# A change to a kernel

A Trainium2 kernel in raw Bass. Each change is traced through the code before it is run; then its result is given, and at the end why.

## The inputs

From the reference program:

~~~python
D_MODEL = 1024
BATCH = 1
SEQ = 2048
DEPTH = 1
CHUNK = 64
HEAD_DIM = 64
ROPE_THETA = 10000.0
EPS = 1e-6
MASK_VALUE = -1e30
BRANCH_W = D_MODEL // 2
N_BRANCH = 3
SWA_HEADS = BRANCH_W // HEAD_DIM
SWA_KV_HEADS = 2
SWA_WINDOW = 128
SWA_WIN_CHUNKS = SWA_WINDOW // CHUNK
DSA_HEADS = BRANCH_W // HEAD_DIM
IDX_HEADS = 4
IDX_DIM = 64
DSA_TOPK_MAX = 256
DSA_QBLOCK = 128
MEM_LEN = 256
MEM_HEADS = 4
MEM_HEAD_DIM = BRANCH_W // MEM_HEADS
A_Q = SWA_HEADS * HEAD_DIM
A_KV = SWA_KV_HEADS * HEAD_DIM
B_Q = DSA_HEADS * HEAD_DIM
B_KV = HEAD_DIM
B_QI = IDX_HEADS * IDX_DIM
B_KI = IDX_DIM
B_WI = IDX_HEADS
C_Q = MEM_HEADS * MEM_HEAD_DIM
GATE_COLS = N_BRANCH * D_MODEL
SPLIT_SIZES = (A_Q, A_KV, A_KV, BRANCH_W,
               B_Q, B_KV, B_KV, B_QI, B_KI, B_WI, BRANCH_W,
               C_Q, BRANCH_W,
               GATE_COLS)
IN_COLS = sum(SPLIT_SIZES)
kernel_name = "hybrid_swa_sink_dsa_memxattn_gated"
_drawn_inputs = setup_inputs
def setup_inputs(seed: int = 0) -> dict:
    key = jax.random.key(seed)
    ks = jax.random.split(key, 12)
    x = jax.random.normal(ks[0], (BATCH, SEQ, D_MODEL), jnp.float32)
    mem = jax.random.normal(ks[1], (BATCH, MEM_LEN, D_MODEL), jnp.float32)
    offsets = jax.random.randint(ks[2], (BATCH, 1), 0, 16, dtype=jnp.int32) * CHUNK
    positions = (jnp.arange(SEQ, dtype=jnp.int32)[None, :] + offsets).astype(jnp.int32)
    g_in = 1.0 + 0.02 * jax.random.normal(ks[3], (DEPTH, D_MODEL), jnp.float32)
    w_in = jax.random.normal(ks[4], (DEPTH, D_MODEL, IN_COLS), jnp.float32) * D_MODEL ** -0.5
    attn_sinks = 0.5 * jax.random.normal(ks[5], (DEPTH, SWA_HEADS), jnp.float32)
    g_mem = 1.0 + 0.02 * jax.random.normal(ks[6], (DEPTH, D_MODEL), jnp.float32)
    w_mem_kv = jax.random.normal(ks[7], (DEPTH, D_MODEL, 2 * BRANCH_W), jnp.float32) * D_MODEL ** -0.5
    w_branch = jax.random.normal(ks[8], (DEPTH, N_BRANCH, BRANCH_W, D_MODEL), jnp.float32) * BRANCH_W ** -0.5
    w_out = jax.random.normal(ks[9], (DEPTH, D_MODEL, D_MODEL), jnp.float32) * D_MODEL ** -0.5
    g_final = 1.0 + 0.02 * jax.random.normal(ks[10], (D_MODEL,), jnp.float32)
    return {'x': x, 'mem': mem, 'positions': positions, 'g_in': g_in, 'w_in': w_in,
            'attn_sinks': attn_sinks, 'g_mem': g_mem, 'w_mem_kv': w_mem_kv,
            'w_branch': w_branch, 'w_out': w_out, 'g_final': g_final}
def setup_inputs(seed=0):
    import zlib
    import numpy as np
    out = dict(_drawn_inputs(seed))
    spreads = {}
    factors = {'g_in': 8.0, 'attn_sinks': 8.0, 'g_mem': 8.0, 'g_final': 2.922}
    for name, (base, spread) in spreads.items():
        noise = np.random.default_rng([zlib.crc32(name.encode()), seed]).standard_normal(out[name].shape)
        drawn = base * np.exp(spread * noise) if base else spread * noise
        out[name] = __import__('jax').numpy.asarray(drawn.astype(out[name].dtype))
    for name, factor in factors.items():
        out[name] = (out[name] * factor).astype(out[name].dtype)
    return out
~~~

## The kernel

This version passes the check below. Parts that the changes do not touch are left out, as marked.

~~~python
from contextlib import ExitStack
import numpy as np
import concourse.bass as bass
from concourse import mybir
F32, F32R, I32 = mybir.dt.float32, mybir.dt.float32r, mybir.dt.int32
ALU = mybir.AluOpType
ACT = mybir.ActivationFunctionType
AX = mybir.AxisListType
P = 128
D, SEQ, MEM = 1024, 2048, 256
KC = D // P
BW = D // 2
BC = BW // P
T = 512
NG = SEQ // T
NT = T // P
CHUNK, HD = 64, 64
TOPK = 256
EPS = 1e-6
# ... lines 20 to 28 stand in the diff
                 first=None, keys=None, chunks=None, groups=None, items=None, parts=None, unit=None,
                 wt=None, u=None, evac=None, used=None, f=None, x=None, y=None, k=None, a=None, tr=None,
                 p=None, before=None, turn_r=None):
        self.kind = kind
        self.role, self.source, self.src, self.which, self.branch, self.g = role, source, src, which, branch, g
        self.i, self.h, self.m, self.tt, self.of, self.col = i, h, m, tt, of, col
        self.kc, self.width, self.moving, self.n_tok, self.first, self.keys = kc, width, moving, n_tok, first, keys
        self.chunks, self.groups, self.items, self.parts, self.unit, self.wt = chunks, groups, items, parts, unit, wt
        self.u, self.evac, self.used, self.f, self.x, self.y = u, evac, used, f, x, y
# ... lines 38 to 44 stand in the diff
    def take(name, k=1):
        n[name] += k
        return n[name] - k
# ... lines 48 to 50 left out
    def unit(role, src, col, kc=KC, width=P, moving="h", n_tok=T, **more):
        st = Step("unit", role=role, src=src, col=col, kc=kc, width=width, moving=moving,
                  n_tok=n_tok, wt=take("wt"), u=take("u"), **more)
        freed(pj_freed, "act", "pj")
        st.evac = pj_freed[-1][1]
        if role in ("kv", "qi", "kiw", "q", "ak", "av", "mv"):
            st.f = take("f")
        if role in ("z", "mk", "cq", "gate"):
            st.x = take("x")
        if role == "up":
# ... lines 61 to 63 left out
            st.n = take("ups")
        steps.append(st)
        return st
# ... lines 67 to 72 stand in the diff
            if k >= 2:
# ... lines 74 to 80 stand in the diff
                if st.role not in ("av", "mv"):
                    st.k = take("k")
                steps.append(Step("turn", unit=st, tr=take("tr")))
# ... lines 84 to 86 left out
    def finish(g):
        steps.append(Step("finish", g=g, tr=take("tr", 2 * NT), y=last_out.y, evac=last_out.evac))
    def norm(source, g):
        steps.append(Step("norm", source=source, g=g, tr=take("tr", KC)))
# ... lines 91 to 124 stand in the diff
            for i in range(2):
                unit("gate", "w_in", GATES + which * D + (m + i) * P, m=m + i)
# ... lines 127 to 135 stand in the diff
        unit("mk", "w_mem_kv", h * P, n_tok=MEM, h=h)
# ... lines 137 to 144 stand in the diff
                ("qi", "w_in", B_QI + P, dict(g=g, i=1)),
                ("kiw", "w_in", B_KIW, dict(g=g, width=HD + 4))])
        if g:
            finish(g - 1)
# ... lines 149 to 180 stand in the diff
        steps.append(Step("split_m", g=g, x=n["x"], y=n["y"]))
        for m in range(KC):
# ... lines 183 to 185 left out
def hybrid_block(nc, x, mem, positions, g_in, w_in, attn_sinks, g_mem, w_mem_kv, w_branch, w_out,
                 g_final, out):
    steps, pj_freed, s_freed, _ = order_of_work()
# ... lines 189 to 197 left out
    with ctx:
        at = [(nc.sbuf_base + 63) // 64 * 64]
        def sb(name, shape, dt=F32, offset=None):
            size = int(np.prod(shape[1:])) * (1 if dt == mybir.dt.uint8 else 4)
            if offset is None:
                offset, at[0] = at[0], at[0] + (size + 31) // 32 * 32
            return nc.alloc_sbuf_tensor_at(name, shape, dt, offset=offset)
# ... lines 205 to 207 left out
        def sem(name):
            return ctx.enter_context(nc.semaphore(name))
        hH, hL = sb("hH", [P, KC, T], F32R), sb("hL", [P, KC, T], F32R)
        raw, wH, wL = (sb(n, [P, 2, KC, P], d) for n, d in (("raw", F32), ("wH", F32R), ("wL", F32R)))
        kA, kB, kiS = (sb(n, [P, SEQ], F32R) for n in ("kA", "kB", "kiS"))
# ... lines 213 to 215 left out
        score = sb("score", [P, NT, SEQ], offset=score_at)
# ... lines 217 to 220 left out
        ob = sb("ob", [P, KC, T], offset=merged_at)
        memkv = sb("memkv", [P, 4096], F32R, offset=merged_at)
# ... lines 223 to 228 stand in the diff
        gfin = sb("gfin", [P, D], offset=zs_at)
        qst_at = region(16384)
        qst = sb("qst", [P, 8, T], F32R, offset=qst_at)
        junk = sb("junk", [P, D], offset=qst_at)
        p_at = region(3 * SEQ * 4)
        prob = sb("prob", [P, 3, SEQ], offset=p_at)
# ... lines 235 to 239 left out
        rel = sb("rel", [P, 2, 1024], offset=p_at + 8192)
        pt_at = region(8192)
        ptH = sb("ptH", [P, 2, T], F32R, offset=pt_at)
        ptL = sb("ptL", [P, 2, T], F32R, offset=pt_at + 4096)
# ... lines 244 to 246 left out
        above = sb("above", [P, SEQ], mybir.dt.uint8, offset=above_at)
        made = sb("made", [P, P], offset=above_at)
        rsum = sb("rsum", [P, 2 * P], offset=above_at + 512)
        cos, sin = sb("cos", [P, NT, 32]), sb("sin", [P, NT, 32])
# ... lines 251 to 258 left out
        ssq, var, rstd, tmp, cnt, need = (small[:, i, :] for i in range(6))
        rden, top, den = (sb(n, [P, 2, NT]) for n in ("rden", "top", "den"))
        snk, esnk, nmx, psum = (sb(n, [P, 2, NT]) for n in ("snk", "esnk", "nmx", "psum"))
# ... lines 262 to 273 stand in the diff
            return ap.unsqueeze(2).broadcast_to([P, n, 2, HD])
        def tabled(table, n):
# ... lines 276 to 280 left out
        PJ = [ctx.enter_context(nc.psum_tensor(f"PJ{i}", [P, T], F32)) for i in range(2)]
        TR = [ctx.enter_context(nc.psum_tensor(f"TR{i}", [P, T], F32)) for i in range(2)]
        SC = [ctx.enter_context(nc.psum_tensor(f"SC{i}", [P, 1024], F32)) for i in range(2)]
# ... lines 284 to 288 left out
        S = {n: sem(n) for n in names}
# ... lines 290 to 292 left out
        units = [st for st in steps if st.kind == "unit"]
# ... lines 294 to 344 left out
        def _(pe):
            def transposes(tr, blocks, parts=False):
                if tr >= 2:
                    pe.wait_ge(S["tr_free"], tr - 1)
                for at_col, src in blocks:
                    k, m = src.shape[0], src.shape[1]
                    bank = TR[tr % 2][0:m, at_col:at_col + k]
                    if parts:
                        last = nc.tensor.transpose(bank.bitcast(F32R), src, identR[0:k, 0:k])
                    else:
                        last = nc.tensor.transpose(bank, src, identR[0:k, 0:k].bitcast(F32))
                last.then_inc(S["tr_full"], 1)
            def scores(it, branch, g, chunks=(0, 1)):
                for c, size, s in [it.chunks[i] for i in chunks if i < len(it.chunks)]:
                    wait_bank(pe, s_freed, s, "s")
# ... lines 360 to 369 stand in the diff
                            lhs, kv = qst[:, it.h, tok], it.h // 4
                            keys = slice(tt * P, tt * P + 256)
# ... lines 372 to 374 left out
                            last = nc.tensor.matmul(bank[:, o:o + 256], lhs, wkB[:, kv, keys], start=False, stop=True)
                        elif branch == "c":
# ... lines 377 to 379 left out
                            last = nc.tensor.matmul(bank[:, o:o + 256], ql, mKH[:, it.h, :], start=False, stop=True)
                    last.then_inc(S["s_full"], 1)
            def turned(it, branch, j):
                slot = held(it, branch)
                if j == 0:
                    if branch == "b":
                        pe.wait_ge(S["p_exp"], it.a + 1)
# ... lines 387 to 393 stand in the diff
            def products(it, branch, j):
                if j == 0:
                    wait_bank(pe, pj_freed, it.u, "pj")
                pe.wait_ge(S["tr_free"], it.tr + j + 1)
# ... lines 398 to 404 stand in the diff
                        col, p = slice(0, T), slice(0, T)
                    elif branch == "b":
                        v = vS[:, 4 * j + b, :, :].rearrange("p a c -> p (a c)")
                        vh, vl = v[:, 0:P], v[:, P:P + HD]
                        col = slice(0, P)
                    else:
# ... lines 411 to 417 stand in the diff
                                                stop=(last_block and i == 2), skip_group_check=True)
                last.then_inc(S["pv_done"], 1)
            pe.wait_ge(S["consts"], 1)
            for st in steps:
                if st.kind == "norm":
# ... lines 423 to 426 left out
                    pe.wait_ge(S["tr_free"], st.tr + KC)
                elif st.kind == "unit":
                    pe.wait_ge(S["lo_ready"], st.wt + 1)
# ... lines 430 to 450 left out
                elif st.kind == "restack":
# ... lines 452 to 454 left out
                    for j in range({"kv": 2, "qi": 4, "kiw": 1, "q": 2, "ak": 4}[un.role]):
                        which, h = divmod(j, nh)
                        transposes(st.tr + j, [(t * P, stack[:, which, (t * nh + h) * P:(t * nh + h + 1) * P])
                                              for t in range(NT)], parts=True)
                elif st.kind == "index":
# ... lines 460 to 469 stand in the diff
                        pe.wait_ge(S["mixed"], st.x)
                        if st.g:
                            pe.wait_ge(S["mem_in"], 16 * st.g)
                    else:
                        pe.wait_ge(S["tr_free"], st.items[0].tr)
# ... lines 475 to 494 left out
        def _(act):
# ... lines 496 to 512 left out
            def exps(it, branch, keys):
# ... lines 514 to 519 left out
                else:
                    if branch == "a":
                        nc.scalar.activation(esnk[:, it.a % 2, :], snk[:, it.a % 2, :], ACT.Exp)
                    bank = SC[it.chunks[0][2] % 2]
                    for tt in range(NT):
                        cols = slice(tt * 256, tt * 256 + 256)
                        last = nc.scalar.activation(slot[:, cols], bank[:, cols], ACT.Exp, bias=nmx[:, it.a % 2, tt:tt + 1],
                                                    scale=scale, accum_out=psum[:, it.a % 2, tt:tt + 1])
                    last.then_inc(S["p_exp"], 1)
            def turned_hi(it, j):
                tr, p = it.tr + j, it.p + j
# ... lines 531 to 537 stand in the diff
            split_hi(1)
            for st in steps:
                if st.kind == "prepare":
# ... lines 541 to 543 left out
                        act.wait_ge(S["small_in"], 64)
                    act.wait_ge(S["x_in"], 16 * n_prepared)
# ... lines 546 to 555 stand in the diff
                        act.wait_ge(S["tr_full"], st.tr + k + 1)
                        nc.scalar.activation(hH[:, k, 0:nt * P], TR[(st.tr + k) % 2][:, 0:nt * P], ACT.Copy,
                                             scale=gcol[:, 0 if st.source == "mem" else 1, k:k + 1]).then_inc(S["h_hi"], 1)
                elif st.kind == "unit":
                    if st.role == "up":
                        act.wait_ge(S["half_done"], st.n + 1)
                        nc.scalar.activation(ub[:, st.x % 2, :], PJ[st.u % 2][:, :], ACT.Copy).then_inc(S["act_pj"], 1)
                    act.wait_ge(S["tile_done"], st.wt + 1)
                    if st.wt + 2 < len(units):
                        split_hi(st.wt + 2)
                    bank = PJ[st.u % 2][0:min(st.width, P), 0:st.n_tok]
                    if st.role in ("z", "mk", "cq", "gate") and st.x >= 2:
                        act.wait_ge(S["mixed"], st.x - 1)
# ... lines 569 to 576 stand in the diff
                        nc.scalar.activation(hi, bank, ACT.Copy)
                        nc.scalar.activation(ub[:, st.x % 2, 0:st.n_tok], bank, ACT.Copy).then_inc(S["act_pj"], 1)
                    elif st.role == "z":
                        nc.scalar.activation(sg[:, st.x % 2, :], bank, ACT.Sigmoid)
                        nc.scalar.activation(ub[:, st.x % 2, :], bank, ACT.Copy).then_inc(S["act_pj"], 1)
                    elif st.role == "gate":
                        nc.scalar.activation(sg[:, st.x % 2, :], bank, ACT.Sigmoid).then_inc(S["act_pj"], 1)
                    elif st.role == "up":
                        nc.scalar.activation(ub[:, (st.x + 1) % 2, :], PJ[(st.u + 1) % 2][:, :], ACT.Copy).then_inc(S["act_pj"], 1)
                    elif st.role == "out":
# ... lines 587 to 593 stand in the diff
                        act.wait_ge(S["tr_full"], st.before)
                    nh = 1 if un.role in ("kv", "kiw") else 2
                    if un.role in ("q", "kiw"):
                        last = nc.scalar.activation(stack_view(0, nh)[:, :, 0, :], t1_heads(nh), ACT.Copy)
                    else:
                        last = nc.scalar.activation(stack_view(0, nh), twice(t1_heads(nh), NT * nh), ACT.Copy)
                    last.then_inc(S["stack_hi"], 1)
                elif st.kind == "index":
                    for tt, h, c, size, s, n in st.parts:
# ... lines 603 to 609 stand in the diff
                    ahead = 1 if b else 2
                    for it in items[:ahead]:
# ... lines 612 to 617 left out
                elif st.kind == "split_y":
                    act.wait_ge(S["dve_pj"], st.used)
                    nc.scalar.activation(ysH[:, :, :], zs[:, :, :], ACT.Copy).then_inc(S["y_hi"], 1)
                elif st.kind == "split_m":
                    act.wait_ge(S["mixed"], st.x)
# ... lines 623 to 631 left out
        def _(pool):
            done = [0]
            def link(ins):
                done[0] += 1
                ins.then_inc(S["pool_step"], 1)
                pool.wait_ge(S["pool_step"], done[0])
# ... lines 638 to 659 left out
            for st in steps:
                if st.kind == "unit":
# ... lines 662 to 667 left out
                        nc.gpsimd.tensor_tensor(mKL[:, st.h, :], b, mKH[:, st.h, :].bitcast(F32), ALU.subtract).then_inc(S["mixed"], 1)
                    elif st.role == "cq":
                        nc.gpsimd.tensor_tensor(qst[:, 4 + st.i, :], b, qst[:, st.i, :].bitcast(F32), ALU.subtract).then_inc(S["mixed"], 1)
                    elif st.role == "z":
# ... lines 672 to 675 left out
                        nc.gpsimd.tensor_tensor(zs[:, st.i, :], a, b, ALU.mult).then_inc(S["mixed"], 1)
                    elif st.role == "up":
                        for half in range(2):
                            pool.wait_ge(S["act_pj"], st.evac + half)
                            a, b = sg[:, (st.x + half) % 2, :], ub[:, (st.x + half) % 2, :]
                            sum_m = merged[:, st.m + half, :]
                            if st.first:
                                nc.gpsimd.tensor_tensor(sum_m, a, b, ALU.mult).then_inc(S["mixed"], 1)
# ... lines 684 to 690 stand in the diff
                    hi = stack_view(0, nh).bitcast(F32)
                    if un.role in ("q", "kiw"):
                        last = nc.gpsimd.tensor_tensor(stack_view(0, nh)[:, :, 1, :], t1_heads(nh), hi[:, :, 0, :], ALU.subtract)
                    else:
                        last = nc.gpsimd.tensor_tensor(stack_view(1, nh), twice(t1_heads(nh), NT * nh), hi, ALU.subtract)
                    last.then_inc(S["stack_lo"], 1)
                elif st.kind == "attention" and st.branch != "b":
                    for it in st.items:
                        pool.wait_ge(S["rden_ready"], it.n + 1)
                        pr = held(it, st.branch).rearrange("p (t c) -> p t c", t=NT)
                        nc.gpsimd.tensor_tensor(pr, pr, rden[:, it.a % 2, :].unsqueeze(2).broadcast_to([P, NT, 256]),
                                                ALU.mult).then_inc(S["p_ready_ac"], 1)
# ... lines 703 to 712 left out
        def _(dve):
            done = [0]
            def link(ins):
                done[0] += 1
                ins.then_inc(S["dve_step"], 1)
                dve.wait_ge(S["dve_step"], done[0])
# ... lines 719 to 735 left out
            def tables(g):
                full, parts = 2 * np.pi, []
# ... lines 738 to 742 left out
                link(TT(ang, at_tok, inv[:, :].unsqueeze(1).broadcast_to([P, NT, 32]), ALU.mult))
                magic = 1.5 * 2.0 ** 23
# ... lines 745 to 758 stand in the diff
                cols = bank[:, 0:NT * P].rearrange("p (t c) -> p t c", t=NT)
                nh = 1 if un.role in ("kv", "kiw") else 2
# ... lines 761 to 782 left out
            def put(tr, dst):
                dve.wait_ge(S["tr_full"], tr + 1)
                nc.vector.tensor_copy(dst, TR[tr % 2][:, :]).then_inc(S["tr_free"], 1)
            def window_values(un, tr):
# ... lines 787 to 795 left out
                TT(lo, src, hi.bitcast(F32), ALU.subtract).then_inc(S["tr_free"], 1)
            def masked(it, i):
# ... lines 798 to 805 stand in the diff
                    highest = top[:, a, 0:1]
                    if i:
                        link(TT(highest, highest, top[:, a, 1:2], ALU.max))
                    TS(nmx[:, a, 0:1], highest, -HD ** -0.5, None, ALU.mult).then_inc(S["p_sub"], 1)
            def maxima(it, branch):
                a, s = it.a % 2, it.chunks[0][2]
                dve.wait_ge(S["s_full"], s + 1)
                sc = SC[s % 2][:, :].rearrange("p (t c) -> p t c", t=NT)
                link(nc.vector.tensor_reduce(top[:, a, :], sc, AX.X, ALU.max))
                if branch == "a":
                    link(TS(top[:, a, :], top[:, a, :], HD ** -0.5, sink[:, it.h:it.h + 1], ALU.mult, ALU.max))
                    link(TS(nmx[:, a, :], top[:, a, :], -1.0, None, ALU.mult))
                    TS(snk[:, a, :], nmx[:, a, :], sink[:, it.h:it.h + 1], None, ALU.add).then_inc(S["p_sub"], 1)
                else:
                    TS(nmx[:, a, :], top[:, a, :], -P ** -0.5, None, ALU.mult).then_inc(S["p_sub"], 1)
# ... lines 821 to 826 left out
                    sums = den[:, a, :]
                nc.vector.reciprocal(rden[:, a, :], sums).then_inc(S["rden_ready"], 1)
# ... lines 829 to 835 stand in the diff
                    rows, tile, tok = slice(0, P), it.h, slice(0, T)
                else:
# ... lines 838 to 840 left out
                if branch == "b":
                    bank = PJ[it.u % 2]
                    link(nc.vector.reciprocal(rsum[0:HD, 0:P], bank[HD:P, 0:P]))
                    link(TT(rsum[rows, P:2 * P], bank[0:HD, 0:P], rsum[0:HD, 0:P], ALU.mult))
                    TT(z, z, rsum[rows, P:2 * P], ALU.mult).then_inc(S["dve_pj"], 1)
                    return
                TT(z, PJ[it.u % 2][rows, 0:tok.stop - tok.start], z, ALU.mult).then_inc(S["dve_pj"], 1)
# ... lines 848 to 882 stand in the diff
                        last = nc.vector.memset(score[half * 64:half * 64 + 64, tt, first:keys], value)
                return last
# ... lines 885 to 887 left out
            for st in steps:
                if st.kind == "prepare":
# ... lines 890 to 893 left out
                    last.then_inc(S["scaled"], 1)
# ... lines 895 to 933 left out
                elif st.kind == "index":
                    for tt, h, c, size, s, m in st.parts:
                        if st.g and (tt, h, c) == (1, 0, 0):
                            dve.wait_ge(S["store"], 16 * st.g)
                        dve.wait_ge(S["act_s"], s_freed[s][1])
                        sc, rl, wt = score[:, tt, c:c + size], rel[:, m % 2, 0:size], wi[:, tt, h:h + 1]
                        if h == 0:
                            ins = TS(sc, rl, wt, None, ALU.mult)
                        else:
# ... lines 943 to 957 stand in the diff
                                masked(items[i], c)
# ... lines 959 to 965 left out
                    for i, it in enumerate(items):
                        if branch != "b" and i + 1 < len(items):
                            reciprocals(items[i + 1], branch)
                        for j in range(it.groups):
# ... lines 970 to 975 stand in the diff
                    if branch == "a":
                        nc.vector.tensor_copy(ckA[:, :, :], wkA[:, :, T:T + P].bitcast(F32))
# ... lines 978 to 981 left out
                elif st.kind == "finish":
                    dve.wait_ge(S["rows_in"], 16 * (st.g + 1))
                    for j in range(2 * NT):
                        tt, half = divmod(j, 2)
                        dve.wait_ge(S["tr_full"], st.tr + j + 1)
                        row = rows[:, tt, half * T:(half + 1) * T]
                        TT(row, TR[(st.tr + j) % 2][:, :], row, ALU.add).then_inc(S["tr_free"], 1)
# ... lines 989 to 994 left out
def kernel(**inputs):
# ... lines 996 to 999 left out
    for name in _INS:
# ... lines 1001 to 1005 left out
        args.append(nc.dram_tensor(f"in_{name}", a.shape, mybir.dt.from_np(a.dtype), kind="ExternalInput").ap())
# ... lines 1007 to 1010 left out
~~~

## The check

Each version is built for the chip and then run in the instruction-level simulator with its race detector on. The run must end, and the outputs must be finite and agree with the reference within bounds. A version can fail by a data race, a semaphore race, a deadlock, NaN or inf, wrong values, a read of memory that it has not written, or a refusal by the build. The simulator fills memory that was never written with NaN and refuses most reads of bytes that still belong to an earlier tile.

## Change 1, to the kernel above

~~~diff
--- before.py
+++ after.py
@@ -20,9 +20,15 @@
 THETA = 10000.0
 MASKED = -1e30
 LOWEST = -3.4028234663852886e38
+PER_PAIR, PER_ITEM = 8, {"c": 2, "a": 2}
 A_Q, A_K, A_V, A_Z = 0, 512, 640, 768
 B_Q, B_KV, B_QI, B_KIW, B_Z = 1280, 1792, 1920, 2176, 2244
 C_Q, C_Z, GATES = 2756, 3268, 3780
+def admissible(g, tt):
+    return max(TOPK, g * T + (tt + 1) * P)
+def chunked(keys):
+    n = 1 if keys <= 1024 else 2
+    return [(c * (keys // n), keys // n) for c in range(n)]
 class Step:
     def __init__(self, kind, role=None, source=None, src=None, which=None, branch=None, g=None, i=None,
                  h=None, m=None, tt=None, of=None, n=None, col=None, kc=None, width=None, moving=None, n_tok=None,
@@ -38,7 +44,7 @@
         self.k, self.a, self.tr, self.p, self.before, self.turn_r, self.n = k, a, tr, p, before, turn_r, n
 def order_of_work():
     steps = []
-    n = dict(wt=0, u=0, tr=0, s=0, f=0, x=0, k=0, a=0, y=0, rel=0, p=0, stacked=0, b_items=0, ac_items=0, ups=0)
+    n = dict(wt=0, u=0, tr=0, s=0, f=0, x=0, k=0, a=0, y=0, rel=0, p=0, stacked=0, b_items=0, ac_items=0, ups=0, counted=0)
     count = dict(act_pj=0, dve_pj=0, act_s=0, dve_s=0)
     pj_freed, s_freed = [], []
     last_out = None
@@ -67,6 +73,8 @@
     def turned(specs):
         units = []
         for k in range(len(specs) + 2):
+            if k >= 2 and units[k - 2].role in ("kv", "qi", "kiw", "q", "ak"):
+                steps.append(Step("halve", unit=units[k - 2], k=units[k - 2].k, before=n["stacked"]))
             if k < len(specs):
                 role, src, col, more = specs[k]
                 units.append(unit(role, src, col, **more))
@@ -74,7 +82,7 @@
                 st = units[k - 2]
                 banks = {"kv": 2, "qi": 4, "kiw": 1, "q": 2, "ak": 4}.get(st.role, 0)
                 if banks:
-                    steps.append(Step("restack", unit=st, tr=take("tr", banks), k=st.k, before=n["stacked"]))
+                    steps.append(Step("restack", unit=st, tr=take("tr", banks), k=st.k))
                     n["stacked"] = n["tr"]
             if 1 <= k <= len(specs):
                 st = units[k - 1]
@@ -91,34 +99,35 @@
     def attention(branch, g):
         if branch == "b":
             items, keys = [(tt, h) for tt in range(NT) for h in range(8)], T * (g + 1)
-            chunks = [(c, min(1024, keys - c)) for c in range(0, keys, 1024)]
         else:
             items, keys = [(None, h) for h in range(4 if branch == "c" else 8)], 256
-            chunks = [(0, NT * 256)]
         group = Step("attention", branch=branch, g=g, keys=keys, items=[])
         group.n = min(4, 3 * SEQ // keys) if branch == "b" else 2
         for tt, h in items:
             it = Step("item", tt=tt, h=h, a=take("a"), u=take("u"), chunks=[])
             it.i = len(group.items) % group.n
-            it.keys = keys
+            it.keys, it.size = (admissible(g, tt), keys) if branch == "b" else (NT * 256, SEQ)
             freed(pj_freed, "dve", "pj")
             it.used = pj_freed[-1][1]
             it.n = take("b_items" if branch == "b" else "ac_items")
-            for c, size in chunks:
+            for c, size in chunked(it.keys):
                 it.chunks.append((c, size, take("s")))
                 if branch == "b":
                     freed(s_freed, "dve", "s")
                 else:
                     s_freed.append(("exp", it.a + 1))
-            it.groups = keys // T if branch == "b" else 2
+            it.groups = -(-it.keys // T)
             it.tr, it.p = take("tr", it.groups), take("p", it.groups)
             group.items.append(it)
+            it.parts = counted(g, PER_ITEM[branch]) if branch != "b" else None
         group.x = n["x"]
         steps.append(group)
-    bits = iter(range(31, -1, -1))
+    def counted(g, k):
+        first = n["counted"]
+        n["counted"] = min(first + k, 32 * NT)
+        return range(first, n["counted"])
     def select_bits(g, k):
-        for _ in range(k):
-            steps.append(Step("bit", g=g, keys=T * (g + 1), i=next(bits)))
+        steps.append(Step("count", g=g, parts=counted(g, k)))
     def branch(which, g):
         steps.append(Step("split_y", y=take("y"), used=count["dve_pj"]))
         for m in range(0, KC, 2):
@@ -127,9 +136,11 @@
             unit("up", "w_branch", m * P, kc=BC, width=2 * P, moving="y", m=m, which=which, y=n["y"],
                  first=(which == 2), g=g)
             if which != 1:
-                select_bits(g, 2)
+                select_bits(g, PER_PAIR)
             elif m == 2 and g + 1 < NG:
                 prepare("x", g + 1)
+            elif m == 4 and g + 1 < NG:
+                steps.append(Step("sines", g=g + 1))
     prepare("mem", 0)
     norm("mem", 0)
     for h in range(4):
@@ -137,8 +148,9 @@
     turned([("mv", "w_mem_kv", BW + h * P, dict(n_tok=MEM, h=h)) for h in range(4)])
     steps.append(Step("save_mem", x=n["x"], tr=n["tr"]))
     prepare("x", 0)
+    steps.append(Step("sines", g=0))
     for g in range(NG):
-        bits = iter(range(31, -1, -1))
+        n["counted"] = 0
         norm("x", g)
         turned([("kv", "w_in", B_KV, dict(g=g)),
                 ("qi", "w_in", B_QI, dict(g=g, i=0)),
@@ -149,32 +161,29 @@
         st = Step("index", g=g, keys=T * (g + 1), parts=[], tr=n["tr"])
         for tt in range(NT):
             for h in range(4):
-                for c in range(0, st.keys, 1024):
-                    st.parts.append((tt, h, c, min(1024, st.keys - c), take("s"), take("rel")))
+                for c, size in chunked(admissible(g, tt)):
+                    st.parts.append((tt, h, c, size, take("s"), take("rel")))
                     freed(s_freed, "act", "s")
         steps.append(st)
         for i in range(4):
             unit("z", "w_in", C_Z + i * P, i=i, g=g, y=n["y"])
-            if i % 2:
-                select_bits(g, 1)
+            select_bits(g, 2)
         for i in range(4):
             unit("cq", "w_in", C_Q + i * P, i=i)
-            if i % 2:
-                select_bits(g, 1)
+            select_bits(g, 2)
         attention("c", g)
         branch(2, g)
         for i in range(4):
             unit("z", "w_in", A_Z + i * P, i=i, g=g, y=n["y"])
-            if i % 2:
-                select_bits(g, 1)
+            select_bits(g, 2)
         turned([("ak", "w_in", A_K, dict(g=g, y=n["y"])), ("av", "w_in", A_V, dict(g=g))]
                + [("q", "w_in", A_Q + i * P, dict(g=g, i=i, of="a")) for i in range(4)])
         attention("a", g)
         branch(0, g)
         for i in range(4):
             unit("z", "w_in", B_Z + i * P, i=i, g=g, y=n["y"])
-        select_bits(g, 10)
-        steps.append(Step("select", g=g, keys=T * (g + 1)))
+        select_bits(g, 32 * NT)
+        steps.append(Step("select", g=g, x=n["x"]))
         turned([("q", "w_in", B_Q + i * P, dict(g=g, i=i, of="b")) for i in range(4)])
         attention("b", g)
         branch(1, g)
@@ -223,6 +232,7 @@
         ys_at = region(16384)
         ysH, ysL = sb("ysH", [P, BC, T], F32R, ys_at), sb("ysL", [P, BC, T], F32R, ys_at + 8192)
         wkA, wkB = (sb(n, [P, 2, P + T], F32R, ys_at + o) for n, o in (("wkA", 0), ("wkB", 5120)))
+        flags, ranks = sb("flags", [P, SEQ], F32, ys_at), sb("ranks", [P, SEQ], F32, ys_at + 8192)
         wv = sb("wv", [P, HD + (NT + 1) * 2 * P], F32R, ys_at + 10240)
         zs_at = region(8192)
         zs = sb("zs", [P, BC, T], offset=zs_at)
@@ -262,12 +272,18 @@
         bits = sb("bits", [P, 5, NT], I32)
         ubits, cand, flip, thr, gi = (bits[:, i, :] for i in range(5))
         assert at[0] <= nc.sbuf_usable_end, at[0]
-        ang, turns, folded = (score[:, 0, i * 128:(i + 1) * 128].rearrange("p (t j) -> p t j", t=NT) for i in range(3))
+        ang, turns, *folded = (score[:, 0, i * 128:(i + 1) * 128].rearrange("p (t j) -> p t j", t=NT) for i in range(4))
         def t1_heads(nh):
             return t1[:, 0:NT * nh * HD].rearrange("p (n c) -> p n c", c=HD)
-        def held(it, branch, of=None):
-            size = it.keys if branch == "b" else SEQ
-            return prob[:, :, :].rearrange("p a c -> p (a c)")[:, it.i * size:it.i * size + (it.keys if branch == "b" else 1024)]
+        def banked(bank, size):
+            return bank[:, 0:size] if size <= 512 else bank[:, :].rearrange("p (a c) -> p a c", a=2)[:, :, 0:size // 2]
+        def halved(chunk):
+            size = chunk.shape[1]
+            return chunk if size <= 512 else chunk.rearrange("p (a c) -> p a c", a=2)
+        def held(it, branch):
+            return prob[:, :, :].rearrange("p a c -> p (a c)")[:, it.i * it.size:it.i * it.size + it.keys]
+        def width(it, j):
+            return min(T, it.keys - j * T)
         def stack_view(which, nh):
             return stack[:, which, 0:NT * nh * P].rearrange("p (n a c) -> p n a c", a=2, c=HD)
         def twice(ap, n):
@@ -360,10 +376,12 @@
                     bank = SC[s % 2]
                     if branch == "b":
                         lhs = qst[:, it.h, it.tt * P:(it.tt + 1) * P]
-                        for o in range(0, size, 512):
-                            nc.tensor.matmul(bank[:, o:o + 512], lhs, kA[:, c + o:c + o + 512], start=True, stop=False)
-                            last = nc.tensor.matmul(bank[:, o:o + 512], lhs, kB[:, c + o:c + o + 512], start=False, stop=True)
-                    for tt in range(NT):
+                        n = size if size <= 512 else size // 2
+                        for half in range(size // n):
+                            to, keys = bank[:, half * 512:half * 512 + n], slice(c + half * n, c + half * n + n)
+                            nc.tensor.matmul(to, lhs, kA[:, keys], start=True, stop=False)
+                            last = nc.tensor.matmul(to, lhs, kB[:, keys], start=False, stop=True)
+                    for tt in range(NT if branch != "b" else 0):
                         o = tt * 256
                         tok = slice(tt * P, (tt + 1) * P)
                         if branch == "a":
@@ -387,7 +405,7 @@
                     else:
                         pe.wait_ge(S["p_ready_ac"], it.n + 1)
                 if branch == "b":
-                    cols = [(4 * j + i) * P for i in range(4)]
+                    cols = [(4 * j + i) * P for i in range(width(it, j) // P)]
                 else:
                     cols = [tt * 256 + j * P for tt in range(NT)]
                 transposes(it.tr + j, [(i * P, slot[:, c:c + P]) for i, c in enumerate(cols)])
@@ -398,7 +416,8 @@
                 H, L = ptH[:, (it.p + j) % 2, :], ptL[:, (it.p + j) % 2, :]
                 bank, odd = PJ[it.u % 2], it.h % 2
                 end = j == it.groups - 1
-                for b in range(1 if branch == "c" else 4):
+                blocks = 1 if branch == "c" else width(it, j) // P
+                for b in range(blocks):
                     p = slice(b * P, (b + 1) * P)
                     if branch == "c":
                         vh, vl = mVH[:, j, it.h * P:(it.h + 1) * P], mVL[:, j, it.h * P:(it.h + 1) * P]
@@ -411,7 +430,7 @@
                         base, col = ((b + j) * 2 + it.h // 4) * P, p
                         vh = wv[:, base:base + P] if odd else wv[:, HD + base:2 * HD + base]
                         vl = wv[:, HD + base:HD + base + P] if odd else wv[:, 2 * HD + base:3 * HD + base]
-                    last_block = end and (branch != "b" or b == 3)
+                    last_block = end and (branch != "b" or b == blocks - 1)
                     for i, (v, pr) in enumerate(((vh, H), (vl, H), (vh, L))):
                         m = HD if (branch == "a" and not odd) or (branch == "b" and i == 1) else P
                         last = nc.tensor.matmul(bank[0:m, col], v, pr[:, p], start=(j == 0 and b == 0 and i == 0),
@@ -460,10 +479,13 @@
                     pe.wait_ge(S["tr_free"], st.tr)
                     for tt, h, c, size, s, _ in st.parts:
                         wait_bank(pe, s_freed, s, "s")
-                        for o in range(0, size, 512):
+                        n = size if size <= 512 else size // 2
+                        for half in range(size // n):
+                            keys = slice(c + half * n, c + half * n + n)
                             for i in range(2):
-                                last = nc.tensor.matmul(SC[s % 2][:, o:o + 512], qst[:, 4 * i + h, tt * P:(tt + 1) * P],
-                                                        kiS[:, c + o:c + o + 512], start=(i == 0), stop=(i == 1))
+                                last = nc.tensor.matmul(SC[s % 2][:, half * 512:half * 512 + n],
+                                                        qst[:, 4 * i + h, tt * P:(tt + 1) * P], kiS[:, keys],
+                                                        start=(i == 0), stop=(i == 1))
                         last.then_inc(S["s_full"], 1)
                 elif st.kind == "attention":
                     if st.branch == "c":
@@ -531,7 +553,7 @@
                 act.wait_ge(S["tr_full"], tr + 1)
                 if p >= 2:
                     act.wait_ge(S["pv_done"], p - 1)
-                nc.scalar.activation(ptH[:, p % 2, :], TR[tr % 2][:, :], ACT.Copy).then_inc(S["pt_hi"], 1)
+                nc.scalar.activation(ptH[:, p % 2, 0:width(it, j)], TR[tr % 2][:, 0:width(it, j)], ACT.Copy).then_inc(S["pt_hi"], 1)
             turn_r = []
             n_prepared = n_root = 0
             split_hi(0)
@@ -546,10 +568,10 @@
                     squares(nt, xs, junk)
                     n_root += 1
                     root(n_root, nt)
-                    if st.source == "x":
-                        for i, table in enumerate((sin, cos)):
-                            act.wait_ge(S["ang_ready"], 2 * st.g + i + 1)
-                            nc.scalar.activation(table[:, :, :], folded, ACT.Sin).then_inc(S["sin_ready"], 1)
+                elif st.kind == "sines":
+                    for i, table in enumerate((sin, cos)):
+                        act.wait_ge(S["ang_ready"], 2 * st.g + i + 1)
+                        nc.scalar.activation(table[:, :, :], folded[i], ACT.Sin).then_inc(S["sin_ready"], 1)
                 elif st.kind == "norm":
                     nt = 2 if st.source == "mem" else NT
                     for k in range(KC):
@@ -569,8 +591,6 @@
                     if st.role in ("kv", "qi", "kiw", "q", "ak", "av", "mv"):
                         if st.f >= 2:
                             act.wait_ge(S["tr_full"], turn_r[st.f - 2] + 1)
-                        if st.role == "q" and st.of == "b":
-                            act.wait_ge(S["selected"], st.g + 1)
                         nc.scalar.activation(fT[0:st.width, st.f % 2, 0:st.n_tok], bank, ACT.Copy).then_inc(S["act_pj"], 1)
                     elif st.role in ("mk", "cq"):
                         hi = mKH[:, st.h, :] if st.role == "mk" else qst[:, st.i, :]
@@ -587,7 +607,7 @@
                         nc.scalar.activation(ob[:, st.m, :], bank, ACT.Copy).then_inc(S["act_pj"], 1)
                 elif st.kind == "turn":
                     turn_r.append(st.tr)
-                elif st.kind == "restack":
+                elif st.kind == "halve":
                     un = st.unit
                     act.wait_ge(S["roped"], st.k + 1)
                     if st.k:
@@ -603,7 +623,7 @@
                         act.wait_ge(S["s_full"], s + 1)
                         if n >= 2:
                             act.wait_ge(S["rel_used"], n - 1)
-                        nc.scalar.activation(rel[:, n % 2, 0:size], SC[s % 2][:, 0:size], ACT.Relu).then_inc(S["act_s"], 1)
+                        nc.scalar.activation(halved(rel[:, n % 2, 0:size]), banked(SC[s % 2], size), ACT.Relu).then_inc(S["act_s"], 1)
                 elif st.kind == "attention":
                     act.wait_ge(S["mixed"], st.x)
                     items, b = st.items, st.branch == "b"
@@ -684,7 +704,7 @@
                             else:
                                 link(nc.gpsimd.tensor_tensor(b, a, b, ALU.mult))
                                 nc.gpsimd.tensor_tensor(sum_m, sum_m, b, ALU.add).then_inc(S["mixed"], 1)
-                elif st.kind == "restack":
+                elif st.kind == "halve":
                     un = st.unit
                     pool.wait_ge(S["stack_hi"], st.k + 1)
                     nh = 1 if un.role in ("kv", "kiw") else 2
@@ -745,14 +765,12 @@
                 for i in range(2):
                     link(TS(turns, ang, 0.5 / np.pi, 0.25 * i, ALU.mult, ALU.add))
                     link(TS(turns, turns, magic, -magic, ALU.add, ALU.add))
+                    link(STT(folded[i], turns, -parts[0], ang, ALU.mult, ALU.add))
+                    for c in parts[1:]:
+                        link(STT(folded[i], turns, -c, folded[i], ALU.mult, ALU.add))
                     if i:
-                        dve.wait_ge(S["sin_ready"], 2 * g + 1)
-                    link(STT(folded, turns, -parts[0], ang, ALU.mult, ALU.add))
-                    for c in parts[1:]:
-                        link(STT(folded, turns, -c, folded, ALU.mult, ALU.add))
-                    if i:
-                        link(TS(folded, folded, np.pi / 2, None, ALU.add))
-                    TS(folded, folded, 3.1415925, -3.1415925, ALU.min, ALU.max).then_inc(S["ang_ready"], 1)
+                        link(TS(folded[i], folded[i], np.pi / 2, None, ALU.add))
+                    TS(folded[i], folded[i], 3.1415925, -3.1415925, ALU.min, ALU.max).then_inc(S["ang_ready"], 1)
             def rope(un, tr, k):
                 bank = TR[tr % 2]
                 dve.wait_ge(S["tr_full"], tr + 1)
@@ -798,8 +816,8 @@
                 a = it.a % 2
                 c, size, s = it.chunks[i]
                 dve.wait_ge(S["s_full"], s + 1)
-                nc.vector.tensor_tensor_reduce(held(it, "b")[:, c:c + size], SC[s % 2][:, 0:size],
-                                               score[:, it.tt, c:c + size], 1.0, LOWEST, ALU.add,
+                nc.vector.tensor_tensor_reduce(halved(held(it, "b")[:, c:c + size]), banked(SC[s % 2], size),
+                                               halved(score[:, it.tt, c:c + size]), 1.0, LOWEST, ALU.add,
                                                ALU.max, top[:, a, i:i + 1]).then_inc(S["dve_s"], 1)
                 if i + 1 == len(it.chunks):
                     dve.wait_ge(S["dve_s"], s_freed[s][1])
@@ -829,7 +847,8 @@
             def turned_lo(it, j):
                 tr, p = it.tr + j, it.p + j
                 dve.wait_ge(S["pt_hi"], p + 1)
-                TT(ptL[:, p % 2, :], TR[tr % 2][:, :], ptH[:, p % 2, :].bitcast(F32), ALU.subtract).then_inc(S["tr_free"], 1)
+                cols = slice(0, width(it, j))
+                TT(ptL[:, p % 2, cols], TR[tr % 2][:, cols], ptH[:, p % 2, cols].bitcast(F32), ALU.subtract).then_inc(S["tr_free"], 1)
             def gated(it, branch):
                 dve.wait_ge(S["pv_done"], it.p + it.groups)
                 if branch == "c":
@@ -848,35 +867,44 @@
             def as_float(bits_in):
                 link(TS(flip, bits_in, 31, 0x7FFFFFFF, ALU.arith_shift_right, ALU.bitwise_xor))
                 link(STT(thr, flip, -2 ** 31, bits_in, ALU.bitwise_or, ALU.bitwise_xor))
-            def counts(keys, compare):
-                for b in range(NT):
-                    link(TS(above[:, 0:keys], score[:, b, 0:keys], thr.bitcast(F32)[:, b:b + 1], 0.0, compare, ALU.add,
-                            accum_out=cnt[:, b:b + 1]))
-            def threshold_bit(keys, bit):
-                if bit == 31:
-                    link(nc.vector.memset(ubits, 0))
-                link(TS(cand, ubits, 1 << bit if bit < 31 else -2 ** 31, None, ALU.bitwise_or))
-                as_float(cand)
-                counts(keys, ALU.is_ge)
-                link(TS(gi, cnt, TOPK - 0.5, None, ALU.is_ge))
-                link(STT(ubits, gi, bit, ubits, ALU.logical_shift_left, ALU.bitwise_or))
-            def select(g, keys):
-                flags, ranks = prob[:, 0, 0:keys], prob[:, 1, 0:keys]
-                as_float(ubits)
-                t = thr.bitcast(F32)
-                counts(keys, ALU.is_gt)
-                link(TS(need, cnt, -1.0, float(TOPK), ALU.mult, ALU.add))
-                for b in range(NT):
-                    sc = score[:, b, 0:keys]
-                    link(TS(flags, sc, t[:, b:b + 1], None, ALU.is_equal))
-                    link(nc.vector.tensor_tensor_scan(ranks, flags, flags, 0.0, ALU.add, ALU.max))
-                    link(STT(flags, ranks, need[:, b:b + 1], flags, ALU.is_le, ALU.mult))
-                    link(STT(flags, sc, t[:, b:b + 1], flags, ALU.is_gt, ALU.add))
-                    link(TS(sc, flags, -1.0, -MASKED, ALU.add, ALU.mult))
-                    last = bar(g, b, keys, MASKED)
-                link(last)
-                dve.sem_inc(S["selected"], 1)
-            def bar(g, tt, keys, value):
+            def count(g, tt, compare):
+                keys = admissible(g, tt)
+                link(TS(above[:, 0:keys], score[:, tt, 0:keys], thr.bitcast(F32)[:, tt:tt + 1], 0.0, compare, ALU.add,
+                        accum_out=cnt[:, tt:tt + 1]))
+            def threshold(g, parts):
+                for part in parts:
+                    bit, tt = 31 - part // NT, part % NT
+                    if tt == 0:
+                        if bit == 31:
+                            link(nc.vector.memset(ubits, 0))
+                        link(TS(cand, ubits, 1 << bit if bit < 31 else -2 ** 31, None, ALU.bitwise_or))
+                        as_float(cand)
+                    count(g, tt, ALU.is_ge)
+                    if tt == NT - 1:
+                        link(TS(gi, cnt, TOPK - 0.5, None, ALU.is_ge))
+                        link(STT(ubits, gi, bit, ubits, ALU.logical_shift_left, ALU.bitwise_or))
+            def select(g, tt, phase):
+                keys = admissible(g, tt)
+                t, sc = thr.bitcast(F32)[:, tt:tt + 1], score[:, tt, 0:keys]
+                fl, rk = flags[:, 0:keys], ranks[:, 0:keys]
+                if phase == 0:
+                    if tt == 0:
+                        as_float(ubits)
+                    count(g, tt, ALU.is_gt)
+                    link(TS(need[:, tt:tt + 1], cnt[:, tt:tt + 1], -1.0, float(TOPK), ALU.mult, ALU.add))
+                elif phase == 1:
+                    link(TS(fl, sc, t, None, ALU.is_equal))
+                elif phase == 2:
+                    link(nc.vector.tensor_tensor_scan(rk, fl, fl, 0.0, ALU.add, ALU.max))
+                elif phase == 3:
+                    link(STT(fl, rk, need[:, tt:tt + 1], fl, ALU.is_le, ALU.mult))
+                elif phase == 4:
+                    link(STT(fl, sc, t, fl, ALU.is_gt, ALU.add))
+                elif phase == 5:
+                    link(TS(sc, fl, -1.0, -MASKED, ALU.add, ALU.mult))
+                    link(bar(g, tt, MASKED))
+            def bar(g, tt, value):
+                keys = admissible(g, tt)
                 for half in range(2):
                     first = g * T + tt * P + (half + 1) * CHUNK
                     if first < keys:
@@ -943,15 +971,23 @@
                             ins = STT(sc, rl, wt, sc, ALU.mult, ALU.add)
                         ins.then_inc(S["rel_used"], 1)
                         dve.wait_ge(S["rel_used"], m + 1)
-                        if h == 3 and c + size == st.keys:
-                            link(bar(st.g, tt, st.keys, LOWEST))
-                elif st.kind == "bit":
-                    threshold_bit(st.keys, st.i)
+                        if h == 3 and c + size == admissible(st.g, tt):
+                            link(bar(st.g, tt, LOWEST))
+                elif st.kind == "count":
+                    threshold(st.g, st.parts)
                 elif st.kind == "select":
-                    select(st.g, st.keys)
+                    dve.wait_ge(S["mixed"], st.x)
+                    for phase in range(6):
+                        select(st.g, 0, phase)
                 elif st.kind == "attention":
                     dve.wait_ge(S["mixed"], st.x)
                     items, branch = st.items, st.branch
+                    def beside(it, j):
+                        if branch != "b":
+                            if j == 1:
+                                threshold(st.g, it.parts)
+                        elif j == 0 and it.tt + 1 < NT and it.h < 6:
+                            select(st.g, it.tt + 1, it.h)
                     def front(i, c):
                         if i < len(items) and c < len(items[i].chunks):
                             if branch == "b":
@@ -970,6 +1006,7 @@
                             turned_lo(it, j)
                             if j == 0 and i:
                                 gated(items[i - 1], branch)
+                            beside(it, j)
                             for c in range(2):
                                 if min(2 * c + 1, it.groups - 1) == j:
                                     front(i + 2, c)
~~~

### Trace

1. Hunks in order.
 - Helpers `admissible` and `chunked`; counter `counted`.
 - New `halve` step ahead of `restack`.
 - Attention items get their own `keys`, `size`, `groups`, `parts`.
 - Bit steps become `count` steps of (bit, tile) parts; new `sines` step.
 - Index parts are sized per tile; `select` carries `x`.
 - `flags`/`ranks` move from `prob` to `ys_at` and `ys_at+8192`.
 - `folded` becomes two tables; `banked`, `halved`, `width` appear; `held` is reshaped.
 - PE score, transpose, product and index widths change.
 - ACT gets narrower `ptH`, the sines step and a halve step; the `selected` wait is gone.
 - Pool gets halve. DVE gets new tables, masked, turned_lo, threshold, select, bar and `beside`.

2. Key counts. `admissible(g, tt)` gives 256, 256, 384, 512 for g=0; 640, 768, 896, 1024 for g=1; 1152 to 1536 for g=2; 1664 to 2048 for g=3. `chunked` keeps up to 1024 whole and cuts 1152 into 2×576 and 2048 into 2×1024. A 576 chunk becomes two halves of 288 at bank columns 0 and 512. `banked` reads `[:, :, 0:288]` of the two 512 halves, and `halved` splits the SBUF side 2×288. Each matmul stays inside one 2 KiB bank. 640 gives 320+320 and 960 gives 480+480; shapes agree.

3. Are unwritten keys or scores read? Tile 0 of g=0 needs kA, kB and kiS up to 256, and 512 are written. Count, select, masked and bar all stop at `admissible`, the extent the index parts write. In `bar`, first = 64 and 128 for g=0, tt=0, both below 256, so `last` is always bound. For a later tile first = g*T+tt*P+64 < keys, so the first half always writes.

4. Products. For 640 keys, groups = 2, widths 512 and 128. PE transposes 4 then 1 blocks, `ptH` and `ptL` cover the same `width`, and `blocks` is 4 then 1. The stop flag falls on j=1, b=0. For c and a, keys is now 1024; groups = 2 and width 512, as before. `held` offsets are `it.i * it.size`: T*(g+1) for b with n = 4,4,4,3 slots (3×2048 fits 6144), and 2048 for the others with 2 slots.

5. Fronts. With groups = 1, both c fall at j=0; with 2, both at j=1; with 3 or 4, c=0 at j=1 and c=1 at j=2 or 3. Every chunk of item i+2 is issued even when it has more chunks than item i. The PE's matching loop is in omitted lines; the `scores` signature takes chunk indices and skips missing ones. `masked` on the last chunk waits `dve_s` before reading both `top` columns.

6. Counting order. Per group: z 8, cq 8, attention c 4×2=8, branch 2 4×8=32, z 8, attention a 8×2=16, branch 0 32. That is 112, and the last `select_bits(g, 32*NT)` is capped to the remaining 16, giving 128. DVE runs `beside` at j==1 item by item, in emission order. Part 0 has bit 31, tt 0 and clears `ubits`; part 127 has bit 0, tt 3. `cand`, `thr`, `cnt` and `gi` are linked.

7. Does `select` finish before masks read it? Tile 0 runs six phases in the `select` step. Tile tt+1 runs phases 0 to 5 at h=0..5, j=0, before the front of the same item. The first masked item of tile tt+1 is i+2 from h=6. Phase 5 at h=5 comes earlier, and its writes are linked. `thr` stays valid because no count runs during attention b.

8. `flags`/`ranks` over ysH, ysL, wkA, wkB and wv. Who still reads those? PE reads of ysH/ysL in branch 0's ups are ended by `dve.wait_ge(S["mixed"], st.x)`: Pool's mixed increment follows `act_pj` of the up unit, which follows PE completion. wkA is copied to `ckA` on DVE after attention a, and branch 0 already overwrote the region. The next writer, `split_y` of branch 1, waits on `dve_pj` for the last item, behind all linked select work (the last phase is at tt=2, h=5). Closed.

9. Removed `selected` wait. It held ACT's `fT` write behind `select`, which used `prob` as scratch. Select now touches only score, above, ys and small tensors, so this reason is gone. No printed line still waits on `selected`; the synchronisation-queue lines are left out.

10. `above` shares bytes with `rsum` (above_at+512, 1024 bytes), and select phase 0 now runs inside attention b. At tt=1, h=0 the stream is `gated(items[i-1])`, ending in an unlinked `TT(z, z, rsum[rows, P:2P])`, then `count` for tile 2. With g=2 it writes 1408 bytes and overlaps the bytes 1024 to 1535 being read. Is it a race? It is write-after-read on one engine. The Trainium skill warns, on its VectorE page, that the drain after each op does not make read-after-write safe; here the direction is the other one, on a queue it describes as strict FIFO, and the earlier op streams its reads before the later writes. The next `rsum` reciprocal follows linked work. It stays the sharpest new adjacency, but no printed line makes it stale.

11. `halve`. It is emitted at iteration k for units[k-2], whose `k` was set at k-1; `before` is the stacked count at the previous restack, unchanged by the move. ACT waits `roped` ≥ k+1, which needs the PE turn of unit k-2, already ahead of unit k's matmuls on PE. Pool's half waits `stack_hi`. No cycle appears: PE unit k does not depend on this halve before its own restack. `turn_r` for `fT` reuse is unaffected.

12. Sines. Two `folded` tables occupy floats 256 to 511 of score tile 0, so table 1 no longer overwrites table 0 and the `sin_ready` wait can go. `turns` is rewritten only after linked reads. ACT's step at m==4 follows prepare at m==2, so `ang_ready` arrives. Index overwrites score tile 0 only after DVE ropes of that group, which need the sines; rope's own wait line is omitted.

13. Exps for branch b receive a `keys` argument in omitted lines; `held` already ends at `it.keys`. The printed lines leave open only whether that argument slices it.

14. Weighing. Widths, counts, slot offsets and scratch lifetimes all close. The riskiest new access is `flags`/`ranks` over the ys region, closed by `dve.wait_ge(S["mixed"], st.x)`; second is `above` against `rsum`, closed by VectorE queue order in the write-after-read direction. The forecast is a pass, with residual doubt on that adjacency and the omitted exps lines.

Verdict before the run: it passes the check (chance of passing: 77 in 100).

### Result

The version failed with a data race.

~~~text
RaceCondition: Single-core race (core 0)
WRITE(above_89) without proper synchronization with prior op READ(rsum_91) which is DVE instruction #2395, but this WRITE is only synchronized with DVE instructions through #2394.
Prior Instruction I-29432 : DVE TensorTensor wait:S[dve_step]>=1310 out=[dt.float32@zs_74_set+132608:[[2048, 64], [1, 128]]] in=[dt.float32@zs_74_set+132608:[[2048, 64], [1, 128]], dt.float32@rsum_91_set+16512:[[256, 64], [1, 128]]] op=AluOpType.mult  update:S[dve_pj]++1
Current Instruction I-29433 : DVE TensorScalarPtr out=[dt.uint8@above_89_set:[[2048, 128], [1, 1408]], dt.float32@small_102_set+18:[[24, 128], [1, 1]]] in=[dt.float32@score_61_set+4096:[[8192, 128], [1, 1408]], dt.float32@bits_110_set+14:[[20, 128], [1, 1]], 0] op0=AluOpType.is_gt reverse0=False op1=AluOpType.add reverse1=False apply_transpose=False is_tensor_scalar_addr=False is_scalar_tensor_tensor=False is_tensor_tensor_scan=False negate_second_output=False  update:S[dve_step]++1
  Fi
~~~

## Trying a fix

Step 10 names the pair but clears it: #2395 is the `rsum` product of item (0, 7), g=2; `count` writes 1408 bytes of `above` for tile 2. That write lacks a completion wait. Waiting for `dve_pj` at `it.used` inside `gated`, on branch b alone, supplies it for every later writer.

~~~diff
--- before.py
+++ after.py
@@ -863,4 +863,5 @@
                     link(TT(rsum[rows, P:2 * P], bank[0:HD, 0:P], rsum[0:HD, 0:P], ALU.mult))
                     TT(z, z, rsum[rows, P:2 * P], ALU.mult).then_inc(S["dve_pj"], 1)
+                    dve.wait_ge(S["dve_pj"], it.used)
                     return
                 TT(z, PJ[it.u % 2][rows, 0:tok.stop - tok.start], z, ALU.mult).then_inc(S["dve_pj"], 1)
~~~

The wait orders the read of `rsum` before `count` for tiles 2 and 3, and before the next group's counts. `it.used` is recorded after `freed`, so it should equal the increments DVE has made by then; that helper is left out, and a count one too high would deadlock. No space or other order changes. The remaining doubt is a second race in select beside attention b, or in the omitted exps lines. Chance of passing: 85 in 100.

The patched version passed the check.

The run confirms that the wait removes the reported race and that `it.used` is reachable; the patched version was not run on a chip. It adds more order than needed: the forecast's "No space or other order changes" is false about order, since DVE now waits after each of the 32 products per group, while the overlap needs it only before phase 0 of tiles 2 and 3 for g=2 and 3. Interleaving of selection with attention b stays.

## Why change 1 failed

The check does not take queue order as ordering a read against a later write on VectorE, as the message shows; a wait or an explicit drain must. In the passing kernel, `counts` ran in the bit and select steps, outside attention b's `gated` calls.

On a chip, likely only the checker objects. The earlier op's operands start at partition 64 and the count's at partition 0. By the Trainium skill's VectorE model of held instructions, a change of start quadrant makes the count wait until earlier Vector instructions finish (not run).

The trace in hindsight. Step 10 went wrong. It found the exact pair and closed it with "a queue it describes as strict FIFO" and the write-after-read direction. Issue order was taken as completion order.

The printed code showed the need. Neighbouring DVE operations that reuse a buffer go through `link`, whose `dve.wait_ge(S["dve_step"], done[0])` waits for completion. The product increments `dve_pj` instead, and nothing between it and the count waited on that. Phase 0 for a tile above 0 even skips the linked `as_float`.

The actual byte overlap is 1024 to 1407, within the range the step gave. For g=1, tiles 2 and 3 write 896 and 1024 bytes and stay below the second half of `rsum`; at tt=0, h=0 no `gated` precedes. Step 14 repeated the mistake by calling the pair closed by queue order. Step 7's "no count runs during attention b" is true only of the `count` steps: the function `count` does run there, in phase 0 of `select`. It only reads `thr`, so `thr` does stay valid. The partition starts, which bear on the chip, were never examined. The other recounted figures hold: 112 parts, then 16, and the chunk sizes.

To carry over. When work is interleaved between existing VectorE operations, check each aliased scratch buffer for an unlinked last reader just before the new first write. Compute the byte overlap for every size. Where there is one, this check requires a completion wait or an explicit drain between the two, even for a write after a read on the same engine.
